# A change to a kernel

A Trainium2 kernel in Tile. Each change is traced through the code before it is run; then its result is given, and at the end why.

## The inputs

From the reference program:

~~~python
D_MODEL = 1024
BATCH = 1
SEQ = 256
DEPTH = 1
N_HEADS = 8
HEAD_DIM = 64
ATTN_WIDTH = N_HEADS * HEAD_DIM
MOBA_BLOCK = 256
MOBA_TOPK = 3
Q_CHUNK = 64
ROPE_THETA = 500000.0
ROT_DIM = HEAD_DIM // 4
CONV_GROUPS = 8
CONV_WIDTH = 512
CONV_K = 3
D_FF = 2816
FFN_CONV_K = 3
GATE_WIDTH = 2 * D_MODEL
IN_WIDTH = 3 * ATTN_WIDTH + 3 * CONV_WIDTH + GATE_WIDTH
DEEPNORM_ALPHA = (2.0 * DEPTH) ** 0.25
DEEPNORM_BETA = (8.0 * DEPTH) ** -0.25
LN_EPS = 1e-5
kernel_name = "hybrid_moba_shortconv_convffn_deepnorm"
_drawn_inputs = setup_inputs
def setup_inputs(seed: int = 0) -> dict:
    key = jax.random.key(seed)
    ks = jax.random.split(key, 16)
    f32 = jnp.float32
    nrm = lambda k, shape, s: jax.random.normal(k, shape, f32) * s
    return {
        "x": jax.random.normal(ks[0], (BATCH, SEQ, D_MODEL), f32),
        "positions": jnp.broadcast_to(jnp.arange(SEQ, dtype=jnp.int32), (BATCH, SEQ)),
        "w_in": nrm(ks[1], (DEPTH, D_MODEL, IN_WIDTH), D_MODEL ** -0.5),
        "b_gate": nrm(ks[2], (DEPTH, GATE_WIDTH), 0.1),
        "w_attn_out": nrm(ks[3], (DEPTH, ATTN_WIDTH, D_MODEL), ATTN_WIDTH ** -0.5),
        "conv_w_mix": nrm(ks[4], (DEPTH, CONV_K, CONV_WIDTH), CONV_K ** -0.5),
        "w_conv_out": nrm(ks[5], (DEPTH, CONV_WIDTH, D_MODEL), CONV_WIDTH ** -0.5),
        "w_o": nrm(ks[6], (DEPTH, D_MODEL, D_MODEL), DEEPNORM_BETA * D_MODEL ** -0.5),
        "ln1_g": 1.0 + nrm(ks[7], (DEPTH, D_MODEL), 0.02),
        "ln1_b": nrm(ks[8], (DEPTH, D_MODEL), 0.02),
        "w_up": nrm(ks[9], (DEPTH, D_MODEL, 2 * D_FF), D_MODEL ** -0.5),
        "conv_w_ffn": nrm(ks[10], (DEPTH, FFN_CONV_K, 2 * D_FF), FFN_CONV_K ** -0.5),
        "w_down": nrm(ks[11], (DEPTH, D_FF, D_MODEL), DEEPNORM_BETA * D_FF ** -0.5),
        "ln2_g": 1.0 + nrm(ks[12], (DEPTH, D_MODEL), 0.02),
        "ln2_b": nrm(ks[13], (DEPTH, D_MODEL), 0.02),
    }
def setup_inputs(seed=0):
    import zlib
    import numpy as np
    out = dict(_drawn_inputs(seed))
    spreads = {}
    factors = {'b_gate': 5.188, 'ln1_g': 2.749, 'ln1_b': 2.867, 'ln2_g': 2.891, 'ln2_b': 2.747}
    for name, (base, spread) in spreads.items():
        noise = np.random.default_rng([zlib.crc32(name.encode()), seed]).standard_normal(out[name].shape)
        drawn = base * np.exp(spread * noise) if base else spread * noise
        out[name] = __import__('jax').numpy.asarray(drawn.astype(out[name].dtype))
    for name, factor in factors.items():
        out[name] = (out[name] * factor).astype(out[name].dtype)
    return out
~~~

## The kernel

This version passes the check below. Parts that the changes do not touch are left out, as marked.

~~~python
import math
from contextlib import ExitStack
import concourse.bass as bass
import concourse.tile as tile
from concourse import mybir
from concourse._compat import with_exitstack
F32 = mybir.dt.float32
F32R = mybir.dt.float32r
BF16 = mybir.dt.bfloat16
I32 = mybir.dt.int32
AF = mybir.ActivationFunctionType
ALU = mybir.AluOpType
P = 128
S = 256
D = 1024
KT = D // P
H = 8
HD = 64
AW = 512
CW = 512
DFF = 2816
NP = DFF // P
ALPHA = 2.0 ** 0.25
EPS = 1e-5
SCALE = 1.0 / math.sqrt(HD)
NEG = -1e30
INV_FREQ = [1.0, 0.1939227432012558, 0.03760603070259094, 0.007292664609849453,
            0.0014142135623842478, 0.00027424818836152554, 5.318295734468848e-05,
            1.0313385246263351e-05]
TWO_PI = 6.283185307179586
PI_LO = 3.1415925
MAGIC = 12582912.0
def two_pi_parts(n, bits):
    parts, rest = [], TWO_PI
    for _ in range(n):
        e = math.floor(math.log2(rest))
        q = 2.0 ** (e - bits + 1)
        c = math.floor(rest / q) * q
        parts.append(c)
        rest -= c
    parts.append(rest)
    return parts
CHUNK = 1024
PIECES = {c: (0, 512, 1024) for c in (1, 3)}
ACT_ISSUES = ((1, 0), (1, 512))
OFF_V, OFF_B, OFF_C, OFF_H, OFF_G = 2 * AW, 3 * AW, 3 * AW + CW, 3 * AW + 2 * CW, 3 * AW + 3 * CW
TAIL = 8
GATES = ((0, 0), (1, 0), (0, 1), (1, 1))
GROUPS = NP // 2
def ffn_order():
    order = []
    for c in range(1, GROUPS):
        order.append(("u", c))
        if c in DOWN_AFTER:
            order.append(("d", DOWN_AFTER.index(c)))
    done = sum(kind == "d" for kind, _ in order)
    return order + [("d", d) for d in range(done, GROUPS)]
DOWN_AFTER = (3, 5, 7, 9)
FFN_ORDER = ffn_order()
def plan():
    chunks, units, first = [], [], {}
    def chunk(*us):
        for k, n, blocks in us:
            assert k * n in (S, CHUNK)
            chunks.append([len(units)])
            units.append((len(units), 0, k, n, blocks))
    def mark(name):
        first[name] = len(units)
    def cols(w, c0):
        chunk(*[(8, P, [(w, 0, 8, c0 + u * P, c0 + (u + 1) * P)]) for u in range(2)])
    def rows(w, k):
        chunk(*[(1, D, [(w, k + u, k + u + 1, 0, D)]) for u in range(2)])
    mark("qk")
    for k in range(KT):
        chunk((1, S, [("xT", k, k + 1, 0, S)]), (2, 512, [("w_in", k, k + 1, 0, 1024)]))
    def wide(w, c0):
        for half in range(2):
            chunk(*[(2, 512, [(w, k, k + 2, c0, c0 + 512)]) for k in (4 * half, 4 * half + 2)])
    for off in (OFF_B, OFF_H, OFF_C, OFF_V):
        mark(off)
        wide("w_in", off)
    for i, (branch, half) in enumerate(GATES):
        mark(("g", i))
        wide("w_in", OFF_G + branch * D + half * 512)
    for nm in ("co", "ao"):
        for half in range(2):
            mark((nm, half))
            chunk(*[(2, 512, [(nm, k, k + 2, half * 512, half * 512 + 512)]) for k in (0, 2)])
    mark("wo")
    for k in range(0, 8, 2):
        rows("w_o", k)
    for kind, c in [("u", 0)] + FFN_ORDER:
        mark((kind, c))
        if kind == "d":
            rows("w_dn", 2 * c)
            continue
        for half in range(2):
            chunk(*[(2, 512, [("w_up", k, k + 1, c0, c0 + 256)
                              for k in (4 * half + 2 * u, 4 * half + 2 * u + 1)
                              for c0 in (256 * c, DFF + 256 * c)]) for u in range(2)])
    return chunks, units, first
def transfers(chunks, units):
    out, at = [], 0
    for c, us in enumerate(chunks):
        end = units[us[-1]][1] + units[us[-1]][2] * units[us[-1]][3]
        cuts = PIECES.get(c, (0, end))
        assert cuts[-1] == end
        out.append([])
        for a, b in zip(cuts, cuts[1:]):
            out[c].append((a, b, at))
            at += P * (b - a)
    return out
@with_exitstack
def layer_kernel(ctx: ExitStack, tc: tile.TileContext, x, wpack, cpack, b_gate, ln1_g, ln1_b, ln2_g, ln2_b, out):
    nc = tc.nc
    cst = ctx.enter_context(tc.tile_pool(name="cst", bufs=1))
    big = ctx.enter_context(tc.tile_pool(name="big", bufs=1))
    wp = ctx.enter_context(tc.tile_pool(name="wp", bufs=1))
    tmp = ctx.enter_context(tc.tile_pool(name="tmp", bufs=1))
    psum = ctx.enter_context(tc.tile_pool(name="psum", bufs=4, space=bass.MemoryType.PSUM))
    single = ExitStack()
    ps_pool = single.enter_context(tc.tile_pool(name="ps", bufs=4, space=bass.MemoryType.PSUM))
    ctx.enter_context(tc.manual_schedule())
    def acc_bank(name):
        return psum.tile([P, 512], F32, tag="acc", name=name)
    def ps_bank(name):
        return ps_pool.tile([P, 512], F32, tag="ps", name=name)
    def scratch(shape, name, bufs=None, tag="scr"):
        return tmp.tile(shape, F32, tag=tag, name=name, bufs=bufs or 5)
    RAW_BUFS, HL_BUFS, PR_BUFS = 6, 9, 4
    TURN = nc.sync
    chunks, plan_units, U = plan()
    blocks = transfers(chunks, plan_units)
    units = [dict(chunk=c, off=off, shape=(k, n), h=None, l=None) for c, off, k, n, _ in plan_units]
    raws = []
    TN = {}
    HOMES = {U["wo"]: ("xT", 0, 2), U["wo"] + 1: ("xT", 1, 2), U["u", 0] + 3: ("e8", 0, 1)}
    def issue_dma(c):
        while len(raws) <= c and len(raws) < len(chunks):
            i = len(raws)
            if i < U[OFF_B] and i % 2 == 0:
                t = scratch([P, S], f"x{i // 2}")
            else:
                t = wp.tile([P, CHUNK], F32, tag="raw", name=f"raw{i}", bufs=RAW_BUFS)
            raws.append(t)
            for a, b, off in blocks[i]:
                queue = nc.scalar if (i, a) in ACT_ISSUES else nc.sync
                queue.dma_start(t[:, a:b], wpack[off:off + P * (b - a)].rearrange("(p n) -> p n", p=P))
    def order_for(u):
        c = u + RAW_BUFS - 1
        issue_dma(max(c, min(2 * c - u, U[OFF_B] - 1)) if u < U[OFF_B] else c)
    def alloc(u, part, tag):
        k, n = units[u]["shape"]
        home = HOMES.get(u)
        if home:
            tag, i, count = home
            if (tag, "w") not in TN:
                TN[tag, "w"] = big.tile([P, 2 * count, CHUNK], F32R, tag=tag, name=f"w_{tag}")
            units[u][part] = TN[tag, "w"][:, 2 * i + (part == "l")].rearrange("p (k n) -> p k n", k=k)
            return
        units[u][part] = wp.tile([P, k, n], F32R, tag=tag, name=f"{tag}{u}", bufs=HL_BUFS)
        if u in SUMS:
            units[u]["+" + part] = ends_home(SUMS[u], part)
    SUMS = {U["d", GROUPS - TAIL // 2] + j: j for j in range(TAIL)}
    def ends_home(j, part):
        if j == 0:
            return tmp.tile([P, 512], F32R, tag="gb", name=f"end{part}", bufs=2)[:, 0:258]
        if "ends" not in TN:
            TN["ends"] = big.tile([P, TAIL - 1, 2, 272], F32R, tag="xT", name="ends")
        return TN["ends"][:, j - 1, int(part == "l"), 0:258]
    def split_start(u):
        order_for(u)
        alloc(u, "h", "wh")
        alloc(u, "l", "wl")
    def split_h(u):
        order_for(u)
        alloc(u, "h", "wh")
        nc.scalar.activation(units[u]["h"], raw_of(u), AF.Copy)
        if u in SUMS:
            j, end = SUMS[u], units[u]["+h"]
            nc.scalar.activation(scratch([P, 512], f"sum{j}"), raw_of(u)[:, 0, 512:1024], AF.Copy, accum_out=sums[:, j:j + 1])
            nc.scalar.activation(end[:, 0:256], raw_of(u)[:, 0, 768:1024], AF.Copy)
    def split_l(u):
        alloc(u, "l", "wl")
        nc.vector.tensor_tensor(units[u]["l"], raw_of(u), units[u]["h"].bitcast(F32), op=ALU.subtract)
        if u in SUMS:
            h, l, both = units[u]["+h"], units[u]["+l"], sums[:, SUMS[u]:SUMS[u] + 1].to_broadcast([P, 2])
            nc.vector.tensor_tensor(l[:, 0:256], raw_of(u)[:, 0, 768:1024], h[:, 0:256].bitcast(F32), op=ALU.subtract)
            nc.gpsimd.tensor_copy(h[:, 256:258], both)
            nc.gpsimd.tensor_tensor(l[:, 256:258], both, h[:, 256:258].bitcast(F32), op=ALU.subtract)
    def raw_of(u):
        un = units[u]
        k, n = un["shape"]
        return raws[un["chunk"]][:, un["off"]:un["off"] + k * n].rearrange("p (k n) -> p k n", k=k)
    def split_part(u, k0, k1, eng=None):
        un = units[u]
        hl_split(un["h"][:, k0:k1], un["l"][:, k0:k1], raw_of(u)[:, k0:k1], eng)
    def split(u, eng=None):
        if u < len(units) and units[u]["h"] is None:
            split_start(u)
            split_part(u, 0, units[u]["shape"][0], eng)
    def hl_split(h, l, src, eng=None):
        nc.scalar.activation(h, src, AF.Copy)
        (eng or nc.vector).tensor_tensor(l, src, h.bitcast(F32), op=ALU.subtract)
    ones = nc.const_aps.tensor(1.0, [P, P], BF16)
    sums = cst.tile([P, 64], F32, name="sums")
    mean = sums[:, TAIL + 2:TAIL + 6]
    ident = cst.tile([P, P], F32, name="ident")
    nc.gpsimd.memset(ident, 0.0)
    nc.gpsimd.affine_select(out=ident, in_=ident, compare_op=ALU.not_equal, fill=1.0, base=0,
                            pattern=[[-1, P]], channel_multiplier=1)
    issue_dma(3)
    warm = ps_bank("warm")
    def warm_up(n):
        for i in range(n):
            nc.tensor.matmul(warm[:, 0:P], ones, ones, start=True, stop=True)
    warm_up(32)
    mask = tmp.tile([P, 512], F32, tag="gb", name="mask", bufs=2)
    nc.gpsimd.memset(mask[:, 0:384], 0.0)
    nc.gpsimd.affine_select(out=mask[:, 256:384], in_=mask[:, 256:384], compare_op=ALU.is_ge, fill=NEG, base=0,
                            pattern=[[-1, P]], channel_multiplier=1)
    MASK = mask[:, 128:384]
    PCOL = [slice(0, 128), slice(128, 384)]
    neghalf = cst.tile([P, 1], F32, name="neghalf")
    nc.gpsimd.memset(neghalf, -0.5)
    neghalf2 = cst.tile([P, 1], F32, name="neghalf2")
    invf = cst.tile([P, 8], F32, name="invf")
    for i, f in enumerate(INV_FREQ):
        nc.gpsimd.memset(invf[:, i:i + 1], f)
    consts = cst.tile([P, 146], F32, name="consts")
    posi = consts[:, 144:146].bitcast(I32)
    xT = big.tile([P, KT, 2, S], F32R, tag="xT", name="xT")
    xh, xl = xT[:, :, 0], xT[:, :, 1]
    def w_ffn(tap, j):
        return consts[:, tap * 44 + j:tap * 44 + j + 1]
    def w_mix(tap, j):
        return consts[:, 132 + tap * 4 + j:133 + tap * 4 + j]
    cs = cst.tile([P, 2, 2, 8], F32, name="cs")
    RT = {}
    def rope_tables(step):
        if step == 0:
            posf = cst.tile([P, 2], F32, name="posf")
            nc.vector.tensor_copy(posf, posi)
            RT["a"] = cst.tile([P, 2, 8], F32, name="ang")
            nc.vector.tensor_tensor(RT["a"], posf[:, :, None].to_broadcast([P, 2, 8]),
                                    invf[:, None, :].to_broadcast([P, 2, 8]), op=ALU.mult)
            RT["n"] = cst.tile([P, 2, 2, 8], F32, name="nrev")
            RT["r"] = cst.tile([P, 2, 2, 8], F32, name="rrem")
# ... lines 249 to 254 left out
        elif step == 1:
            for f in range(2):
                nc.vector.scalar_tensor_tensor(r[:, f], n[:, f], -parts[0], ang, op0=ALU.mult, op1=ALU.add)
            for c in parts[1:3]:
                nc.vector.scalar_tensor_tensor(r, n, -c, r, op0=ALU.mult, op1=ALU.add)
        else:
            for c in parts[3:]:
                nc.vector.scalar_tensor_tensor(r, n, -c, r, op0=ALU.mult, op1=ALU.add)
# ... lines 263 to 265 left out
    def mm3(o, ah, al, bh, bl, start, stop):
        nc.tensor.matmul(o, ah, bh, start=start, stop=False)
        nc.tensor.matmul(o, ah, bl, start=False, stop=False)
        nc.tensor.matmul(o, al, bh, start=False, stop=stop)
    def unit_rows(u, k0, banks, ah, al, first, last, ts=(0, 1)):
        un = units[u]
        nk = un["shape"][0]
        for t in ts:
            for k in range(nk):
                mm3(banks[t], ah[:, k0 + k, t * P:(t + 1) * P], al[:, k0 + k, t * P:(t + 1) * P],
                    un["h"][:, k, :], un["l"][:, k, :], first and k == 0, last and k == nk - 1)
    def unit_cols(u, o, bh, bl, n0=0):
        un = units[u]
        nk = un["shape"][0]
        for k in range(nk):
            wh, wl = un["h"][:, k, n0:n0 + P], un["l"][:, k, n0:n0 + P]
            nc.tensor.matmul(o, wh, bh[:, k, :], start=k == 0, stop=False)
            nc.tensor.matmul(o, wh, bl[:, k, :], start=False, stop=False)
            nc.tensor.matmul(o, wl, bh[:, k, :], start=False, stop=k == nk - 1)
    def unit_cols_wide(u, bank, b):
        un = units[u]
        nk = un["h"].shape[1]
        for k in range(nk):
            nc.tensor.matmul(bank, un["h"][:, k, :], b[:, k].rearrange("p a s -> p (a s)"), start=k == 0, stop=False)
        for k in range(nk):
            nc.tensor.matmul(bank[:, 0:S], un["l"][:, k, :], b[:, k, 0], start=False, stop=k == nk - 1)
    LA = 4
    cur = {"u": 0}
    def ahead(u):
        for v in range(cur["u"], u + LA + 1):
            split(v)
        cur["u"] = max(cur["u"], u + LA + 1)
    QUADS = P // 32
    turned = ctx.enter_context(tc.tile_pool(name="turned", bufs=2, space=bass.MemoryType.DRAM))
    taps = [cst.tile([P, 2, S + 1], F32, name=f"tap{r}") for r in range(2)]
    second = tmp.tile([P, S + 1], F32, tag="z", name="second", bufs=1)
# ... lines 302 to 304 left out
    def rows_of(x):
        return x.rearrange("p (b i) -> p b i", i=32)
    def turn512(out, rows):
        nc.vector.transpose(out.rearrange("p q g i -> p g q i"), rows.rearrange("p (g q j) -> p g q j", g=4, j=32))
    qk = big.tile([P, 2, 2, AW], F32, tag="rows", name="qk")
    qks = big.tile([P, 2, QUADS, 2, 4, 32], F32, tag="x", name="qks")
    qkT = big.tile([P, 2, KT, S], F32R, tag="b16", name="qkT")
    vpt = big.tile([P, 3584], F32R, tag="c16", name="vpt")
    vp = vpt[:, 0:2048].rearrange("p (t g e d) -> p t g e d", t=2, g=4, e=4)
    PT = [vpt[:, 2048:3584].rearrange("p (a j n) -> p a j n", a=2, j=2)]
    aT = big.tile([P, 2, 4, S], F32R, tag="d8", name="aT")
    yT = big.tile([P, 2, 4, S], F32R, tag="e8", name="yT")
    def rope(t):
        xv = qk[:, t].rearrange("p a (h d) -> p (a h) d", d=HD)[:, :, 0:16].rearrange("p h (i f) -> p h i f", i=2)
        a = scratch([P, 16, 2, 8], f"ra{t}")
        b = scratch([P, 16, 2, 8], f"rb{t}")
        co = cs[:, 0, t][:, None, None, :].to_broadcast([P, 16, 2, 8])
        si = cs[:, 1, t][:, None, None, :].to_broadcast([P, 16, 2, 8])
        nc.vector.tensor_tensor(a, xv, co, op=ALU.mult)
        nc.vector.tensor_tensor(b, xv, si, op=ALU.mult)
        nc.vector.tensor_tensor(xv[:, :, 0, :], a[:, :, 0, :], b[:, :, 1, :], op=ALU.subtract)
        nc.vector.tensor_tensor(xv[:, :, 1, :], a[:, :, 1, :], b[:, :, 0, :], op=ALU.add)
    def qk_turn(t):
        for a in range(2):
            turn512(qks[:, t, :, a], qk[:, t, a])
    def qk_write(t):
        if t == 0:
            TN["qkd"] = turned.tile([P, 2, QUADS, 256], F32, tag="qk", name="qkd", bufs=1)
        for b in range(QUADS):
            nc.sync.dma_start(TN["qkd"].rearrange("(q j) t b r -> j t b q r", q=QUADS)[:, t, b],
                              qks[32 * b:32 * b + 32, t].rearrange("j q a g i -> j q (a g i)"))
    def qk_read():
        land = TN["qkl"] = big.tile([P, 2, QUADS, KT, 32], F32, tag="rows", name="qkl")
        nc.sync.dma_start(land.rearrange("p t b f i -> p (t b f i)"), TN["qkd"].rearrange("p t b r -> p (t b r)"))
    def qkl(n):
        return TN["qkl"].rearrange("p t b f i -> p f (t b) i")[:, 2 * n:2 * n + 2]
    def qk_part(a, n):
        return qkT[:, a, 2 * n:2 * n + 2, :].rearrange("p f (b i) -> p f b i", i=32)
    def qk_high(n):
        nc.scalar.activation(qk_part(0, n), qkl(n), AF.Copy)
    def qk_low(n):
        nc.vector.tensor_tensor(qk_part(1, n), qkl(n), qk_part(0, n).bitcast(F32), op=ALU.subtract)
    SB, SM, PR = {}, {}, {}
    def scores(ps):
        for p in ps:
            SB[p] = [ps_bank(f"s{p}_{j}") for j in range(2)]
        for p in ps:
            for t in range(2):
                n = (t + 1) * P
                if t == 0:
                    for a in range(2):
                        for j in range(2):
                            hs = slice(j * HD, (j + 1) * HD)
                            nc.tensor.matmul(SB[p][j][:, 0:256].rearrange("p (b n) -> p b n", b=2)[:, 0:2 - a],
                                             qkT[hs, a, p, 0:P], qkT[hs, 0:2 - a, 4 + p, 0:P], start=a == 0, stop=a == 1)
                    continue
                for a, b in ((0, 0), (0, 1), (1, 0)):
                    for j in range(2):
                        hs = slice(j * HD, (j + 1) * HD)
                        nc.tensor.matmul(SB[p][j][:, t * 256:t * 256 + n], qkT[hs, a, p, t * P:(t + 1) * P],
                                         qkT[hs, b, 4 + p, 0:n], start=a + b == 0, stop=a == 1)
    def low_scores(p):
        low = TN["sl", p] = scratch([P, 2, P], f"sl{p}")
        for j in range(2):
            nc.scalar.activation(low[:, j], SB[p][j][:, P:2 * P], AF.Copy)
        nc.gpsimd.affine_select(out=low, in_=low, compare_op=ALU.is_ge, fill=NEG, base=0, pattern=[[0, 2], [-1, P]],
                                channel_multiplier=1)
    def masked(p, t):
        if t == 0:
            SM[p] = (scratch([P, 2, 384], f"sm{p}", tag="pr", bufs=PR_BUFS),
                     tmp.tile([P, 16], F32, tag="st", name=f"st{p}", bufs=4))
        sm, st = SM[p]
        for j in range(2):
            nc.vector.tensor_tensor_reduce(
                out=sm[:, j, PCOL[t]], in0=SB[p][j][:, t * 256:t * 256 + P * (t + 1)], in1=MASK if t else TN["sl", p][:, j], scale=SCALE,
                scalar=-3.0e38, op0=ALU.add, op1=ALU.max, accum_out=st[:, 2 * t + j:2 * t + j + 1])
        if t == 1:
            nc.vector.tensor_scalar(st[:, 4:8], st[:, 0:4], -1.0, None, op0=ALU.mult)
    def exps(p):
        sm, st = SM[p]
        for t in range(2):
            for j in range(2):
                i = 2 * t + j
                nc.scalar.activation(sm[:, j, PCOL[t]], sm[:, j, PCOL[t]], AF.Exp, bias=st[:, 4 + i:5 + i],
                                     accum_out=st[:, 8 + i:9 + i])
        PR[p] = (sm, st)
    def normalize(p):
        pr, st = PR[p]
        for t in range(2):
            for j in range(2):
                i = 2 * t + j
                nc.scalar.activation(pr[:, j, PCOL[t]], pr[:, j, PCOL[t]], AF.Copy, scale=st[:, 12 + i:13 + i])
    def inverse(p):
        st = PR[p][1]
        nc.vector.reciprocal(st[:, 12:16], st[:, 8:12])
    def probs_turn(p):
        pr = PR[p][0]
        stg = scratch([P, QUADS, 6, 32], f"ps{p}", tag="ps", bufs=2)
        nc.vector.transpose(stg.rearrange("p q m i -> p m q i"),
                            pr.rearrange("p j n -> p (j n)").rearrange("p (m q i) -> p m q i", q=QUADS, i=32))
        TN["ps", p] = stg
    def probs_write(p):
        d = turned.tile([P, QUADS, 192], F32, tag="pt", name=f"pd{p}")
        TN["pd", p] = d
        nc.sync.dma_start(d, TN.pop(("ps", p)).rearrange("p q m i -> p q (m i)"))
    def probs_read(p):
        land = PR.pop(p)[0].rearrange("p j n -> p (j n)").rearrange("p (b m i) -> p b m i", b=QUADS, i=32)
        d = TN.pop(("pd", p))
        for q in range(QUADS):
            nc.sync.dma_start(land[32 * q:32 * q + 32].rearrange("j b m i -> j b (m i)"),
                              d.rearrange("(b j) q r -> j b q r", b=QUADS)[:, :, q])
        TN["pl", p] = land.rearrange("p b m i -> p m b i")
    def probs_part(p, a):
        return PT[p % 3][:, a].rearrange("p j (m b i) -> p (j m) b i", m=3, i=32)
    def probs_high(p):
        if 0 < p < 3:
            PT.append(big.tile([P, 2, 2, 384], F32R, tag=("x", "rows")[p - 1], name=f"PT{p}"))
        nc.scalar.activation(probs_part(p, 0), TN["pl", p], AF.Copy)
    def probs_low(p):
        nc.vector.tensor_tensor(probs_part(p, 1), TN.pop(("pl", p)), probs_part(p, 0).bitcast(F32), op=ALU.subtract)
    def attend(p):
        PR[p, "o"] = [ps_bank(f"av{p}_{j}") for j in range(2)]
        for j in range(2):
            b = PR[p, "o"][j]
            v = [vp[:, t, p, 2 * j:2 * j + 2].rearrange("p e d -> p (e d)") for t in range(2)]
            nc.tensor.matmul(b.rearrange("p (a q) -> p a q", a=2), v[0], PT[p % 3][:, :, j, 0:256], start=True, stop=False)
            nc.tensor.matmul(b.rearrange("p (a q) -> p a q", a=2)[:, :, 128:256], v[1], PT[p % 3][:, :, j, 256:384],
                             start=False, stop=True)
    def attend_act(p):
        PR[p, "c"] = scratch([P, 2, S], f"ac{p}")
        for j in range(2):
            hs, ls = slice(j * HD, (j + 1) * HD), slice((1 - j) * HD, (2 - j) * HD)
            nc.scalar.activation(PR[p, "c"][hs, 0], PR[p, "o"][j][hs, S:2 * S], AF.Copy)
            nc.scalar.activation(PR[p, "c"][hs, 1], PR[p, "o"][j][ls, 0:S], AF.Copy)
    def attend_dve(p):
        c = PR[p, "c"]
        for j in range(2):
            hs = slice(j * HD, (j + 1) * HD)
            nc.vector.tensor_tensor(c[hs, 0], PR[p, "o"][j][hs, 0:S], c[hs, 0], op=ALU.add)
        nc.gpsimd.tensor_tensor(c[:, 0], c[:, 0], c[:, 1], op=ALU.add)
    def attend_high(p):
        nc.scalar.activation(aT[:, 0, p, :], PR[p, "c"][:, 0], AF.Copy)
    def attend_low(p):
        nc.vector.tensor_tensor(aT[:, 1, p, :], PR.pop((p, "c"))[:, 0], aT[:, 0, p, :].bitcast(F32), op=ALU.subtract)
    tasks, ended, pending = [], {}, []
    QK_LATE = 3
    def task(name, needs, act=None, dve=None, cost=0.0, pe=None):
        tasks.append((name, needs, act, dve, cost, pe))
    def step(k, budget, ahead):
        now, more = [], True
        while more:
            more = False
            for t in list(tasks):
                name, needs, act, dve, cost, pe = t
                if any(n not in ended or ended[n] + lag > k for n, lag in needs):
                    continue
                if not pe and cost and (budget <= 0 or cost > budget + 0.3):
# ... lines 462 to 466 left out
                if pe:
                    pe()
                else:
                    now.append(t)
                break
# ... lines 472 to 478 left out
    def evac_rows(i, banks):
        for t in range(2):
            nc.scalar.activation(qk[:, t, i, :], banks[t], AF.Copy)
    def v_high(t):
        nc.scalar.activation(vp[:, t, :, 0:4:3], GB["v"][t].rearrange("p (g e d) -> p g e d", g=4, e=2), AF.Copy)
    def v_low(t):
        nc.vector.tensor_tensor(vp[:, t, :, 1:3], GB["v"][t].rearrange("p (g e d) -> p g e d", g=4, e=2),
                                vp[:, t, :, 0:4:3].bitcast(F32), op=ALU.subtract)
    C0 = U[OFF_B]
    def x_split(k):
        hl_split(xh[:, k, :], xl[:, k, :], raws[2 * k])
    def qk_split(k):
        if k < KT:
            x_split(k)
            u = U["qk"] + 2 * k + 1
            if k < 3:
                split_start(u)
                split_part(u, 0, 1)
                split_part(u, 1, 2)
            split(u)
    banks = [[acc_bank(f"{m}{t}") for t in range(2)] for m in "qk"]
    def qk_passes(k, m, ts, ps):
        un = units[U["qk"] + 2 * k + 1]
        wh, wl = un["h"][:, m, :], un["l"][:, m, :]
        for t in ts:
            for p in ps:
                nc.tensor.matmul(banks[m][t], (xl if p == 2 else xh)[:, k, t * P:(t + 1) * P], wl if p == 1 else wh,
                                 start=k == 0 and p == 0, stop=k == KT - 1 and p == 2)
    split_start(1)
    nc.sync.dma_start(consts, cpack)
# ... lines 509 to 518 left out
    qk_split(2)
    for k in range(1, KT):
        for m in range(2):
            if k >= KT - 2:
                split(C0 + 2 * (k - KT + 2) + m)
            qk_passes(k, m, (0, 1), (0, 1, 2))
            if k == KT - 1:
                evac_rows(m, banks[m])
        qk_split(k + 2)
# ... lines 528 to 530 left out
    CB = {}
    def conv_h_act():
        CB["h"] = [scratch([P, CW], f"ch{t}") for t in range(2)]
        for t in range(2):
            nc.scalar.activation(CB["h"][t], GB["h"][t], AF.Copy)
    def conv_z(t):
        z = CB["h"][t]
        nc.vector.tensor_tensor(z, GB["c"][t], z, op=ALU.mult)
        turn512(CB["s"][:, 0, t], z)
    def conv_b(t):
        if t == 0:
            CB["s"] = big.tile([P, 2, 2, QUADS, 4, 32], F32, tag="x", name="convs")
        turn512(CB["s"][:, 1, t], GB["b"][t])
    def conv_write(n):
        d = turned.tile([2, P, 512], F32, tag="cv", name=f"cvd{n}")
        CB["d", n] = d
        nc.sync.dma_start(d.rearrange("t p n -> p t n"), CB["s"][:, n].rearrange("p t q g i -> p t (q g i)"))
    def conv_read(n):
        if n == 1:
            CB["l"] = big.tile([P, 2, 2 * QUADS, 4, 32], F32, tag="rows", name="convl")
        dv = CB.pop(("d", n)).rearrange("t (b j) (q r) -> j (t b) q r", b=QUADS, q=QUADS)
        for q in range(QUADS):
            nc.sync.dma_start(CB["l"][32 * q:32 * q + 32, n].rearrange("j b g i -> j b (g i)"), dv[:, :, q])
    def mix_act(g):
        nc.scalar.activation(rows_of(taps[g % 2][:, 0, 1:S + 1]), CB["l"][:, 0, :, g], AF.Copy, scale=w_mix(0, g))
    def mix_dve(g):
        z, sec = CB["l"][:, 0, :, g], second
        nc.vector.scalar_tensor_tensor(rows_of(sec[:, 1:S + 1]), z, w_mix(1, g), rows_of(taps[g % 2][:, 0, 0:S]),
                                       op0=ALU.mult, op1=ALU.add)
        nc.vector.scalar_tensor_tensor(z, z, w_mix(2, g), rows_of(sec[:, 0:S]), op0=ALU.mult, op1=ALU.add)
    def mix_pool(g):
        z = CB["l"][:, 0, :, g]
        nc.gpsimd.tensor_tensor(z, z, CB["l"][:, 1, :, g], op=ALU.mult)
    def mix_high(h):
        nc.scalar.activation(yT[:, 0, 2 * h:2 * h + 2].rearrange("p g (b i) -> p g b i", i=32),
                             CB["l"][:, 0].rearrange("p b g i -> p g b i")[:, 2 * h:2 * h + 2], AF.Copy)
    def mix_low(h):
        part = [yT[:, a, 2 * h:2 * h + 2].rearrange("p g (b i) -> p g b i", i=32) for a in range(2)]
        nc.vector.tensor_tensor(part[1], CB["l"][:, 0].rearrange("p b g i -> p g b i")[:, 2 * h:2 * h + 2],
                                part[0].bitcast(F32), op=ALU.subtract)
    GB = {}
    gates = None
    def gate_bias(i):
        branch, half = GATES[i]
        GB["b", i] = tmp.tile([P, 512], F32, tag="gb", name=f"gb{i}", bufs=2)
        nc.sync.dma_start(GB["b", i], bass.AP(tensor=b_gate.tensor, offset=b_gate.offset + branch * D + half * 512,
                                              ap=[[0, P], [1, 512]]))
    def gate_dve(i, t):
        nc.vector.tensor_tensor(gates[:, i, t], GB["g", i][t], GB["b", i], op=ALU.add)
    def gate_act(i, t):
        nc.scalar.activation(gates[:, i, t], gates[:, i, t], AF.Sigmoid)
    def rope_turn(t):
        rope(t)
        qk_turn(t)
        qk_write(t)
    MX = {}
    def mix_conv(t, n):
        g = gates[:, 2 * n + 1, t]
        nc.vector.tensor_tensor(g, g, GB["co", t, n], op=ALU.mult)
    def mix_attn(t, n):
        g, c = gates[:, 2 * n, t], gates[:, 2 * n + 1, t]
        nc.vector.tensor_tensor(g, g, GB["ao", t, n], op=ALU.mult)
    def mix_add(t, n):
        g, c = gates[:, 2 * n, t], gates[:, 2 * n + 1, t]
        (nc.vector if t and n else nc.gpsimd).tensor_tensor(g, g, c, op=ALU.add)
    def mix_turn(t, n):
        g = gates[:, 2 * n, t]
        MX["s", t, n] = scratch([P, QUADS, 4, 32], f"ms{t}{n}")
        turn512(MX["s", t, n], g)
    def mix_write(t, n):
        MX["d", t, n] = turned.tile([P, 512], F32, tag="mx", name=f"md{t}{n}")
        nc.sync.dma_start(MX["d", t, n], MX.pop(("s", t, n)).rearrange("p q g i -> p (q g i)"))
    def mix_read(t, n):
        land = MX["l", t, n] = scratch([P, QUADS, 4, 32], f"ml{t}{n}")
        d = MX.pop(("d", t, n)).rearrange("(b j) (q r) -> j b q r", b=QUADS, q=QUADS)
        for q in range(QUADS):
            nc.sync.dma_start(land[32 * q:32 * q + 32].rearrange("j b g i -> j b (g i)"), d[:, :, q])
    def mT_part(a, t, n):
        return mT[:, a, 4 * n:4 * n + 4, t * P:(t + 1) * P].rearrange("p g (b i) -> p g b i", i=32)
    def mixed(t, n):
        nc.scalar.activation(mT_part(0, t, n), MX["l", t, n].rearrange("p b g i -> p g b i"), AF.Copy)
        nc.vector.tensor_tensor(mT_part(1, t, n), MX.pop(("l", t, n)).rearrange("p b g i -> p g b i"),
                                mT_part(0, t, n).bitcast(F32), op=ALU.subtract)
    def load_ln1(c, i):
        TN["ln1", c, i] = scratch([P, 512], f"ln1{c}{i}", tag="pr", bufs=PR_BUFS)
        g = (ln1_g, ln1_b)[i]
        nc.gpsimd.dma_start(TN["ln1", c, i], bass.AP(tensor=g.tensor, offset=g.offset + 512 * c, ap=[[0, P], [1, 512]]))
    def load_x(t):
        if t == 0:
            TN["x"] = big.tile([P, 2, D], F32, tag="x", name="xr")
        nc.sync.dma_start(TN["x"][:, t], x[0, t * P:(t + 1) * P])
    LATE = dict(cy=((0, 1), (4, 6)), ay=((2, 3), (5, 7)), ma=((2, 3), (5, 7)), mt=((3, 4), (6, 7)), mw=((4, 5), (7, 8)),
                mr=((5, 6), (8, 8)))
    def late_task(name, early, late=None):
        for t in range(2):
            for n in range(2):
                gate = [(("gg", 2 * n + (name == "cy"), t), 0)] if name in ("cy", "ay") else []
                task((name, t, n), [(("late", LATE[name][t][n]), 0)] + gate, early and (lambda t=t, n=n: early(t, n)),
                     late and (lambda t=t, n=n: late(t, n)))
# ... lines 630 to 653 left out
    task("br", [("bw", 2), (("qk", 0), 0), (("qk", 1), 0), (("qk", 2), 0), (("qk", 3), 0)], pe=lambda: conv_read(1))
    task(("x", 0), [(("at", 3), 1)], pe=lambda: load_x(0))
    task(("x", 1), [(("late", 10), 0)], pe=lambda: load_x(1))
    for c in range(2):
# ... lines 658 to 670 left out
    for p in range(4):
        task(("ph", p), [(("pr", p), 2)] + ([], [("zr", 1)], [(("yh", 0), 1), (("yh", 1), 1)], [(("at", 0), 1)])[p], None, lambda p=p: probs_high(p))
        task(("pl", p), [(("ph", p), 1)], None, lambda p=p: probs_low(p), 0.8)
        task(("at", p), [(("pl", p), 3), (("m", p % 2 + 2), 1)] + ([(("ad", p - 2), 1)] if p > 1 else []), pe=lambda p=p: attend(p))
        task(("ad", p), [(("at", p), 1)], lambda p=p: attend_act(p), lambda p=p: attend_dve(p), 0.7)
        task(("ah", p), [(("ad", p), 1)], lambda p=p: attend_high(p), lambda p=p: attend_low(p), 0.33)
    for i in range(4):
        task(("gb", i), [(("m", 3), 2)] if i == 1 else [(("gs", i - 2, 1), 2)] if i else [("gb", 1)], pe=lambda i=i: gate_bias(i))
        for t in range(2):
            task(("gs", i, t), [(("g", i), 1), (("gb", i), 1), ("s1", 0)], None, lambda i=i, t=t: gate_dve(i, t), 0.6)
# ... lines 681 to 689 left out
    def mid_ahead(k):
        la = LA + max(0, min(2, (k - 8) // 4))
        while done["h"] < min(k + la + 2, MID):
            split_h(C0 + done["h"])
            done["h"] += 1
        while done["l"] < min(k + la + 1, MID):
            split_l(C0 + done["l"])
            done["l"] += 1
    def mid_slot(k, budget=1.6):
        step(k, budget, mid_ahead)
    ended["start"] = 0
    MID = U["co", 0] + 8 - C0
    for nm, off in (("b", OFF_B), ("h", OFF_H), ("c", OFF_C), ("v", OFF_V)):
        GB[nm] = [acc_bank(f"{nm}{t}") for t in range(2)]
        for c in range(4):
            u = U[off] + c
            unit_rows(u, 2 * c, GB[nm], xh, xl, c == 0, c == 3)
            if c == 3:
                ended["g" + nm] = u - C0
            mid_slot(u - C0)
    gates = big.tile([P, 4, 2, 512], F32, tag="b16", name="gates")
    for i in range(4):
        GB["g", i] = [acc_bank(f"g{i}{t}") for t in range(2)]
        ended["g0", i] = U["g", i] - C0
        for c in range(4):
            u = U["g", i] + c
            unit_rows(u, 2 * c, GB["g", i], xh, xl, c == 0, c == 3)
            if c == 3:
                ended["g", i] = u - C0
            mid_slot(u - C0)
    mT = big.tile([P, 2, KT, S], F32R, tag="c16", name="mT")
    Y0 = U["co", 0] - C0
    SPLITS = {2: (9,), 3: (10,), 4: (11,), 5: (12, 13), 6: (14,), 7: (15,), 8: (16, 17), 9: (18, 19), 10: (20,)}
    def late_ahead(k):
        mid_ahead(k)
        for j in SPLITS.get(k - Y0, ()):
            split_h(U["co", 0] - 1 + j)
        for j in SPLITS.get(k - Y0, ()):
            split_l(U["co", 0] - 1 + j)
    def late_slot(k):
        ended["late", k - Y0] = k
        step(k, 9, late_ahead)
    k = Y0
    while done["l"] < done["h"]:
        split_l(C0 + done["l"])
        done["l"] += 1
    OUTPUTS = [(nm, 0, n) for nm in ("co", "ao") for n in range(2)] + [(nm, 1, n) for n in range(2) for nm in ("co", "ao")]
    for nm, t, n in OUTPUTS:
        src = yT if nm == "co" else aT
        bank = GB[nm, t, n] = (acc_bank if nm == "co" else ps_bank)(f"{nm}{t}{n}")
        for c in range(2):
            unit_rows(U[nm, n] + c, 2 * c, {t: bank}, src[:, 0], src[:, 1], c == 0, c == 1, ts=(t,))
        ended[nm, t, n] = k
        late_slot(k)
        k += 1
    def norm_stats(r, stats, pieces):
        mv = tmp.tile([P, 4], F32, tag="mv", name="mv", bufs=4)
        nc.vector.bn_aggr(mv[:, 0:2], stats[:, 0:pieces, :])
        nc.gpsimd.tensor_tensor(mv[:, 3:4], mv[:, 1:2], neghalf, op=ALU.pow)
        return mv
    def norm_apply(o, r, mv, g, b):
        nc.vector.scalar_tensor_tensor(o, r, mv[:, 0:1], g, op0=ALU.subtract, op1=ALU.mult)
        nc.vector.scalar_tensor_tensor(o, o, mv[:, 3:4], b, op0=ALU.mult, op1=ALU.add)
    def norm_second(r, mv, ln, cs):
        nc.vector.scalar_tensor_tensor(r[:, cs], r[:, cs], mv[:, 3:4], ln[:, 1, cs], op0=ALU.mult, op1=ALU.add)
    def norm_first(r, mv, ln, cs):
        nc.vector.scalar_tensor_tensor(r[:, cs], r[:, cs], mv[:, 0:1], ln[:, 0, cs], op0=ALU.subtract, op1=ALU.mult)
    x1 = big.tile([P, 2, D], F32, tag="d8", name="x1")
    x1T = big.tile([P, KT, 2, S], F32R, tag="xT", name="x1T")
    def residual(t, nh, bank, res, r, stats, piece, c0, c1):
        nc.vector.scalar_tensor_tensor(r[:, c0:c1], res[:, t, c0:c1], ALPHA, bank[:, c0 - nh * 512:c1 - nh * 512],
                                       op0=ALU.mult, op1=ALU.add)
        nc.vector.bn_stats(stats[:, piece, :], r[:, c0:c1])
        if piece == 0:
            nc.vector.tensor_scalar(stats[:, 0, 2:3], stats[:, 0, 2:3], EPS * D, None, op0=ALU.add)
    def norm1(t, r, stats):
        mv = norm_stats(r, stats, 2)
        for c in range(2):
            cc = slice(c * 512, (c + 1) * 512)
            norm_apply(x1[:, t, cc], r[:, cc], mv, TN["ln1", c, 0], TN["ln1", c, 1])
    def wo_rows(ks, t, banks, nhs=(0, 1)):
        for ps in ((0, 1), (2,)):
            for k in ks:
                un = units[U["wo"] + k]
                for nh in nhs:
                    for p in ps:
                        nc.tensor.matmul(banks[nh], mT[:, p // 2, k, t * P:(t + 1) * P],
                                         un["hl"[p % 2]][:, 0, nh * 512:(nh + 1) * 512],
                                         start=k == 0 and p == 0, stop=k == 7 and p == 2)
    xr = TN["x"]
    r1 = [xr[:, t] for t in range(2)]
    st1 = [tmp.tile([P, 4, 6], F32, tag="stats", name=f"stats{t}", bufs=2) for t in range(2)]
    banks = [acc_bank(f"o0{nh}") for nh in range(2)]
    for c in range(4):
        wo_rows((2 * c, 2 * c + 1), 0, banks)
        late_slot(k)
        k += 1
    for nh in range(2):
        residual(0, nh, banks[nh], xr, r1[0], st1[0], nh, nh * 512, nh * 512 + 512)
    mv = norm_stats(r1[0], st1[0], 2)
    halves = [slice(0, 512), slice(512, D)]
    for c, cc in enumerate(halves):
        nc.vector.scalar_tensor_tensor(x1[:, 0, cc], r1[0][:, cc], mv[:, 0:1], TN["ln1", c, 0], op0=ALU.subtract, op1=ALU.mult)
    mixed(1, 1)
    for c, cc in enumerate(halves):
        nc.vector.scalar_tensor_tensor(x1[:, 0, cc], x1[:, 0, cc], mv[:, 3:4], TN["ln1", c, 1], op0=ALU.mult, op1=ALU.add)
    nc.scalar.activation(neghalf2, neghalf, AF.Silu)
    banks = [acc_bank(f"o1{nh}") for nh in range(2)]
    for c in range(2):
        wo_rows((2 * c, 2 * c + 1), 1, banks)
        if c == 0:
            split(U["u", 0] + 1)
            split(U["u", 0] + 2)
        else:
            split(U["u", 0] + 3)
        step(k, 9, lambda k: None)
        k += 1
    step(k, 9, lambda k: None)
    assert not tasks, [t[0] for t in tasks]
    wo_rows(range(4, 8), 1, banks, (0,))
    def x1_transpose(t, cs=(0, 1)):
        for c in cs:
            b = ps_bank(f"x1t{t}{c}")
            for j in range(4):
                nc.tensor.transpose(b[:, j * P:(j + 1) * P], x1[:, t, (4 * c + j) * P:(4 * c + j + 1) * P], ident)
            hl_split(x1T[:, 4 * c:4 * c + 4, 0, t * P:(t + 1) * P], x1T[:, 4 * c:4 * c + 4, 1, t * P:(t + 1) * P],
                     b.rearrange("p (j t) -> p j t", j=4))
    def load_ln2():
        TN["ln2"] = big.tile([P, 2, D], F32, tag="e8", name="ln2")
        for i, g in enumerate((ln2_g, ln2_b)):
            nc.gpsimd.dma_start(TN["ln2"][:, i, :], bass.AP(tensor=g.tensor, offset=g.offset, ap=[[0, P], [1, D]]))
    FT = {}
    def f_tile(i):
        g = i // 8
        if g not in FT:
            FT[g] = big.tile([P, 8, 2, S], F32R, tag=("b16", "c16", "b16")[g], name=f"f{g}")
        return FT[g][:, i % 8]
    stg = big.tile([P, 2, 2, QUADS, 4, 32], F32, tag="rows", name="stg")
    uts = big.tile([P, 2, 2 * QUADS, 4, 32], F32, tag="x", name="uts")
    UT, FF, DR, reads = {}, {}, {}, {}
    def exchange(c):
        d = turned.tile([2, P, 512], F32, tag="u", name=f"ud{c}")
        UT[c] = uts[:, c % 2]
        DR[c] = d
        TURN.dma_start(d.rearrange("t p n -> p t n"), stg[:, c % 2].rearrange("p t q g i -> p t (q g i)"))
    def collect(c):
        dv = DR.pop(c).rearrange("t (b j) (q r) -> j (t b) q r", b=QUADS, q=QUADS)
        for q in range(QUADS):
            TURN.dma_start(UT[c][32 * q:32 * q + 32].rearrange("j b g i -> j b (g i)"), dv[:, :, q])
    def unit_of(i, a):
        return UT[i // 2][:, :, 2 * a + i % 2, :]
    def conv_act(i, a):
        j = a * NP + i
        nc.scalar.activation(rows_of(taps[i % 2][:, a, 1:S + 1]), unit_of(i, a), AF.Copy, scale=w_ffn(0, j))
    def conv_dve(i, a):
        j = a * NP + i
        first, sec = taps[i % 2][:, a], second
        if a == 0:
            FF["c", i] = scratch([P, 2, S], f"fc{i}", tag="pr", bufs=PR_BUFS)
        nc.vector.scalar_tensor_tensor(rows_of(sec[:, 1:S + 1]), unit_of(i, a), w_ffn(1, j), rows_of(first[:, 0:S]),
                                       op0=ALU.mult, op1=ALU.add)
        nc.vector.scalar_tensor_tensor(rows_of(FF["c", i][:, a]), unit_of(i, a), w_ffn(2, j), rows_of(sec[:, 0:S]),
                                       op0=ALU.mult, op1=ALU.add)
    def glu_act(i):
        FF["s", i] = scratch([P, S], f"fs{i}")
        nc.scalar.activation(FF["s", i], FF["c", i][:, 0], AF.Silu)
    def glu_dve(i):
        FF["f", i] = scratch([P, S], f"ff{i}")
        nc.gpsimd.tensor_tensor(FF["f", i], FF.pop(("s", i)), FF.pop(("c", i))[:, 1], op=ALU.mult)
    def high_act(i):
        nc.scalar.activation(f_tile(i)[:, 0, :], FF["f", i], AF.Copy)
    def low_dve(i):
        ft = f_tile(i)
        nc.vector.tensor_tensor(ft[:, 1, :], FF.pop(("f", i)), ft[:, 0, :].bitcast(F32), op=ALU.subtract)
    def take(k, budget):
        out, used = [], set()
        for item in list(pending):
            if budget > 0 and item[0] <= k and item[1] not in used:
                used.add(item[1])
                out.append(item)
                pending.remove(item)
                budget -= item[2]
        return out
    def release(c, at):
        for e in range(2):
            i = 2 * c + e
            for a in range(2):
                pending.append((at, i, 1.0, lambda i=i, a=a: conv_act(i, a), lambda i=i, a=a: conv_dve(i, a)))
            pending.append((at, i, 0.45, lambda i=i: glu_act(i), lambda i=i: glu_dve(i)))
            pending.append((at, i, 0.45, lambda i=i: high_act(i), lambda i=i: low_dve(i)))
    residual(1, 0, banks[0], xr, r1[1], st1[1], 0, 0, 512)
    x1_transpose(0)
# ... lines 882 to 886 left out
    def up0_rows(t):
        bank = acc_bank("up0_1") if t else ps_bank("up0_0")
        for c in range(4):
            if t == 0 and c == 3:
                x1_transpose(1, (0,))
            unit_rows(u0 + c, 2 * c, {t: bank}, x1T[:, :, 0], x1T[:, :, 1], c == 0, c == 3, ts=(t,))
        return bank
    b0 = up0_rows(0)
    x1_transpose(1, (1,))
    turn512(stg[:, 0, 0], b0)
    for v in range(4, 8):
        split(u0 + v)
    cur["u"] = u0 + 8
    b1 = up0_rows(1)
    turn512(stg[:, 0, 1], b1)
    exchange(0)
    reads[0] = 0
    release(0, 4)
    single.close()
    pairs = ctx.enter_context(tc.tile_pool(name="pairs", bufs=2, space=bass.MemoryType.PSUM))
    def ps_pair(name):
        return pairs.tile([P, 2, 512], F32, tag="pair", name=name)
    dacc = [[acc_bank(f"d{t}{nh}") for nh in range(2)] for t in range(2)]
    def down(i, ts=(0, 1), nhs=(0, 1)):
        un = units[U["d", i // 2] + i % 2]
        ft = f_tile(i)
        for t in ts:
            for nh in nhs:
                mm3(dacc[t][nh], ft[:, 0, t * P:(t + 1) * P], ft[:, 1, t * P:(t + 1) * P],
                    un["h"][:, 0, nh * 512:(nh + 1) * 512], un["l"][:, 0, nh * 512:(nh + 1) * 512],
                    i == 0, i == NP - 1 or (t == 1 and nh == 1 and i == NP - TAIL - 1))
    def down_part(i, bank, c):
        un = units[U["d", i // 2] + i % 2]
        fh, fl = (f_tile(i)[:, a, P:2 * P] for a in range(2))
        n = 258 if c == 3 else 256
        wh, wl = (un["+" + part] if c == 3 else un[part][:, 0, c * 256:(c + 1) * 256] for part in "hl")
        for a, b in ((fh, wh), (fh, wl), (fl, wh)):
            nc.tensor.matmul(bank[:, 0:n], a, b, start=False, stop=i == NP - 1 and a is fl, skip_group_check=True)
    seq = []
    for kind, c in FFN_ORDER:
        if kind == "u":
            seq += [("u", (c, h), U["u", c] + h) for h in range(4)]
        else:
            seq += [("d" if 2 * c < NP - TAIL else "t", 2 * c + e, U["d", c] + e) for e in range(2)]
    done = {"h": cur["u"] - seq[0][2], "l": cur["u"] - seq[0][2]}
    def slot(k, budget=1.5):
# ... lines 933 to 935 left out
        for item in items:
            item[3]()
        la = LA if k < 20 else LA + 1
        while done["h"] < min(len(seq), k + la + 2):
            split_h(seq[done["h"]][2])
# ... lines 941 to 948 left out
    for k, (kind, i, u) in enumerate(seq[:tail_from]):
        if k == LN2_AT:
            load_ln2()
        if kind == "u":
            c, h = i
            if h == 0:
                pair = ps_pair(f"up{c}")
            unit_rows(u, 2 * h, [pair[:, 0], pair[:, 1]], x1T[:, :, 0], x1T[:, :, 1], h == 0, h == 3)
            if h == 3:
                turn512(stg[:, c % 2, 0], pair[:, 0])
                turn512(stg[:, c % 2, 1], pair[:, 1])
                exchange(c)
                reads[k + 2] = c
                release(c, k + 5)
        else:
            down(i)
        slot(k, 0.5 if kind == "u" and i[1] == 3 else 1.5)
    ln2 = TN["ln2"]
    last = {}
    def finish(t):
        r = x1[:, t]
        stats = tmp.tile([P, 4, 6], F32, tag="stats", name=f"rstats{t}", bufs=2)
        if t == 0:
# ... lines 972 to 975 left out
            for c in range(2, 4):
                last[c] = ps_pair(f"e{c}")[:, 0]
                nc.vector.scalar_tensor_tensor(last[c][:, 0:256], x1[:, 1, c * 256:c * 256 + 256], ALPHA,
                                               dacc[1][1][:, c * 256 - 512:c * 256 - 256], op0=ALU.mult, op1=ALU.add)
                nc.scalar.activation(scratch([P, 256], f"half{c}"), last[c][:, 0:256], AF.Copy,
                                     accum_out=sums[:, TAIL + c - 2:TAIL + c - 1])
            nc.vector.tensor_tensor(last[3][:, 256:258], sums[:, TAIL:TAIL + 1].to_broadcast([P, 2]),
                                    sums[:, TAIL + 1:TAIL + 2].to_broadcast([P, 2]), op=ALU.add)
            for nh in range(2):
                residual(t, nh, dacc[t][nh], x1, r, stats, nh, nh * 512, nh * 512 + 512)
        else:
            for i in range(NP - TAIL, NP):
                down(i, (t,), (0,))
# ... lines 989 to 992 left out
            for c in (3, 2):
# ... lines 994 to 997 left out
                if c == 3:
                    nc.vector.scalar_tensor_tensor(mean[:, 3:4], last[3][:, 256:257], 1.0 / D, mean[:, 2:3], op0=ALU.mult, op1=ALU.add)
                    norm_first(r, mean[:, 3:4], ln2, slice(0, 512))
                    nc.vector.scalar_tensor_tensor(r[:, cc], last[c][:, 0:256], mean[:, 3:4], ln2[:, 0, cc], op0=ALU.subtract, op1=ALU.mult)
        mv = norm_stats(r, stats, 2 if t == 0 else 4)
        if t == 0:
            for c in range(2):
# ... lines 1005 to 1015 left out
_INS = ['x', 'b_gate', 'ln1_g', 'ln1_b', 'ln2_g', 'ln2_b']
def packed(inputs):
    import numpy as np
    f = {k: np.asarray(v) for k, v in inputs.items()}
    mats = dict(xT=f["x"][0].T, w_in=f["w_in"][0], ao=f["w_attn_out"][0], co=f["w_conv_out"][0], w_o=f["w_o"][0],
                w_up=f["w_up"][0], w_dn=f["w_down"][0])
    chunks, units, _ = plan()
    rows = np.zeros((len(chunks), P, CHUNK), np.float32)
    for c, off, k, n, blocks in units:
        for w, k0, k1, c0, c1 in blocks:
# ... lines 1026 to 1033 left out
def kernel(**inputs):
# ... lines 1035 to 1039 left out
    for name, a in {**{n: np.ascontiguousarray(inputs[n]) for n in _INS}, **packed(inputs)}.items():
        arrays[f"in_{name}"] = a
        aps[name] = nc.dram_tensor(f"in_{name}", a.shape, mybir.dt.from_np(a.dtype), kind="ExternalInput").ap()
    o = nc.dram_tensor("out_0", (1, S, D), F32, kind="ExternalOutput").ap()
# ... lines 1044 to 1048 left out
~~~

## The check

Each version is built for the chip and then run in the instruction-level simulator with its race detector on. The run must end, and the outputs must be finite and agree with the reference within bounds. A version can fail by a data race, a semaphore race, a deadlock, NaN or inf, wrong values, a read of memory that it has not written, or a refusal by the build. The simulator fills memory that was never written with NaN and refuses most reads of bytes that still belong to an earlier tile. Tile gives a tile its slot at its first write; tiles of one tag take their slots in the order in which the code first writes them, while other ready work may be reordered; a deadlock over slots is found when the kernel is built.

## Change 1, to the kernel above

~~~diff
--- before.py
+++ after.py
@@ -47,6 +47,7 @@
 TAIL = 8
 GATES = ((0, 0), (1, 0), (0, 1), (1, 1))
 GROUPS = NP // 2
+STEP = 4
 def ffn_order():
     order = []
     for c in range(1, GROUPS):
@@ -158,7 +159,9 @@
                 TN[tag, "w"] = big.tile([P, 2 * count, CHUNK], F32R, tag=tag, name=f"w_{tag}")
             units[u][part] = TN[tag, "w"][:, 2 * i + (part == "l")].rearrange("p (k n) -> p k n", k=k)
             return
-        units[u][part] = wp.tile([P, k, n], F32R, tag=tag, name=f"{tag}{u}", bufs=HL_BUFS)
+        home = wp.tile([P, CHUNK + 32], F32R, tag=tag, name=f"{tag}{u}", bufs=HL_BUFS)
+        at = STEP * ((u if part == "h" else 5 * u + 3) % 8) if u >= U["u", 1] else 0
+        units[u][part] = home[:, at:at + k * n].rearrange("p (k n) -> p k n", k=k)
         if u in SUMS:
             units[u]["+" + part] = ends_home(SUMS[u], part)
     SUMS = {U["d", GROUPS - TAIL // 2] + j: j for j in range(TAIL)}
@@ -399,7 +402,7 @@
         nc.vector.reciprocal(st[:, 12:16], st[:, 8:12])
     def probs_turn(p):
         pr = PR[p][0]
-        stg = scratch([P, QUADS, 6, 32], f"ps{p}", tag="ps", bufs=2)
+        stg = scratch([P, QUADS, 6, 32], f"ps{p}", tag="ps", bufs=1)
         nc.vector.transpose(stg.rearrange("p q m i -> p m q i"),
                             pr.rearrange("p j n -> p (j n)").rearrange("p (m q i) -> p m q i", q=QUADS, i=32))
         TN["ps", p] = stg
@@ -755,7 +758,7 @@
     def norm_first(r, mv, ln, cs):
         nc.vector.scalar_tensor_tensor(r[:, cs], r[:, cs], mv[:, 0:1], ln[:, 0, cs], op0=ALU.subtract, op1=ALU.mult)
     x1 = big.tile([P, 2, D], F32, tag="d8", name="x1")
-    x1T = big.tile([P, KT, 2, S], F32R, tag="xT", name="x1T")
+    x1T = big.tile([P, KT, 2, S + STEP], F32R, tag="xT", name="x1T")[:, :, :, 0:S]
     def residual(t, nh, bank, res, r, stats, piece, c0, c1):
         nc.vector.scalar_tensor_tensor(r[:, c0:c1], res[:, t, c0:c1], ALPHA, bank[:, c0 - nh * 512:c1 - nh * 512],
                                        op0=ALU.mult, op1=ALU.add)
~~~

### Trace

1. The hunks in order.
 - `STEP = 4` is a new module constant.
 - `alloc` takes a `[P, CHUNK + 32]` tile from tag `wh` or `wl` (9 slots each) and hands out a view `at` elements in.
 - `probs_turn` lowers tag `ps` in pool `tmp` from 2 slots to 1.
 - `x1T` becomes a `[P, 8, 2, 260]` tile on tag `xT`, sliced to 256 columns. No PSUM bank and no explicit semaphore changes.

2. Does the view in `alloc` stay inside its tile? For `h`, `at = 4 * (u % 8)`, and for `l`, `4 * ((5u + 3) % 8)`, so the largest is 28. Each unit reaching `alloc` has `k * n` of 1024: shape (2, 512) or (1, 1024). The (1, 256) units are the x pieces, handled without `alloc`; the calls use `2 * k + 1`, `C0 + ...` or later units. The end is 28 + 1024 = 1052, below 1056. Before `U["u", 1]`, `at` is 0. That key exists because `FFN_ORDER` opens with `("u", 1)` and `plan` marks it.

3. Does any consumer need a tile object rather than a view? `split_l` calls `.bitcast(F32)` on the view, and `hl_split` does so on a further slice. `HOMES` units already hand out `TN[tag, "w"][:, ...].rearrange(...)`, and those go through the same splits. `unit_rows`, `wo_rows`, `down` and `down_part` only index `[:, k, ...]`. The name `home` is reused after its earlier branch has returned. Rows of 512 remain contiguous, and `at` is a multiple of 16 bytes, so the element alignment rule in the Trainium skill's SBUF page holds.

4. Are the pad elements read? Each split writes the entire view, normally on ScalarE for `h` and VectorE for `l`, and each matmul reads only through that view. Up to 32 elements per slot stay unwritten and unread. The NaN fill there cannot escape.

5. Does `x1T` still work with row pitch 260? Writers use `x1T[:, 4 * c:4 * c + 4, 0, t * P:(t + 1) * P]`, columns 0 to 255. Readers take `x1T[:, :, 0]` and then `[:, k, t * P:(t + 1) * P]`: 128 contiguous elements. A merge of `a` and `s` would fail on this pitch, and `unit_cols_wide` contains `rearrange("p a s -> p (a s)")`. Is it used for x1T? `plan` gives the FFN's up units shape (2, 512), whose 512-wide rows could not be its stationary operand, and `cols` in `plan` has no printed caller. The printed uses are `unit_rows`. That suspicion does not develop.

6. Space: 18 slots grow by 128 bytes, 2304 in all. Tag `xT` was 8 * 2 * 256 * 4 = 16384 and is now 16640, adding 256; `w_xT` (16384) and `ends` (15232) fit within it. Tag `ps` gives back 4 * 6 * 32 * 4 = 3072. The net is minus 512 bytes, and 4224 is 132 * 32, so it needs no extra rounding.

7. Does one `ps` slot starve? `probs_turn(p)` writes the slot on VectorE; `probs_write(p)` reads it by a DMA on `nc.sync` and drops the handle. For p = 1 the transpose must wait for the DMA of p = 0; likewise 2 on 1 and 3 on 2. Tile generates that wait, so the reuse is not a race. `probs_read` lands in the `pr` tile, so it does not hold `ps`.

8. Can that wait form a cycle? The DMA sits on the sync queue behind weight loads from `issue_dma`. In `mid_ahead`, `split_h(u)` asks for chunk u + 5, which reuses the raw slot of u - 1; `split_l(u - 1)` follows in the same call. If the write of p is emitted before the turn of p + 1, earlier loads depend on VectorE work already ahead of that turn, and no cycle arises. A cycle needs turn p + 1 placed before the write of p together with a preceding load waiting on later VectorE work.

9. The tasks issuing turns and writes are in left-out lines 658 to 670, and `step` is partly left out. The visible budget of 1.6 and per-step gating spread probability tasks over p, but do not prove the order. This stays a possible deadlock, not a shown one.

10. Weighing: the views, pitch and space all close. The riskiest new access is the second `probs_turn` into the only `ps` slot; the release is the DMA in `probs_write`, which takes `TN.pop(("ps", p))` and needs no later turn. No printed line puts two turns before a write. The forecast is a pass, with a slot deadlock as the main alternative.

Verdict before the run: it passes the check (chance of passing: 83 in 100).

### Result

The version passed the check. It also gave the right result on a Trainium2 chip.

## Why change 1 passed

A near version deadlocked:

~~~text
DeadlockException: Deadlock detected!
Tile wl66_1619 (needed by I-1620, InstTensorTensor from kernel.py::188) is waiting for a slot of tag 'wl' of pool 'wp' (bufs=8); all of that tag's slots are held by wl58_1463, wl59_1495, wl60_1497, wl61_1524, wl62_1551, wl63_1593, wl64_1595, wl65_1617.
Tile raw72_1634 (needed by I-1635, InstDMACopy from kernel.py::149) is waiting for a slot of tag 'raw' of pool 'wp' (bufs=6); all of that tag's slots are held by raw66_1520, raw67_1547, raw68_1585, raw69_1589, raw70_1609, raw71_1613.
If the tiles on a line above must be live at the same time, raise bufs= for their tag or give some of them another tag.
[cut]
~~~

From that version to this one:

~~~diff
--- before.py
+++ after.py
@@ -160,5 +160,5 @@
             units[u][part] = TN[tag, "w"][:, 2 * i + (part == "l")].rearrange("p (k n) -> p k n", k=k)
             return
-        home = wp.tile([P, CHUNK + 32], F32R, tag=tag, name=f"{tag}{u}", bufs=HL_BUFS - (part == "l"))
+        home = wp.tile([P, CHUNK + 32], F32R, tag=tag, name=f"{tag}{u}", bufs=HL_BUFS)
         at = STEP * ((u if part == "h" else 5 * u + 3) % 8) if u >= U["u", 1] else 0
         units[u][part] = home[:, at:at + k * n].rearrange("p (k n) -> p k n", k=k)
@@ -403,5 +403,5 @@
     def probs_turn(p):
         pr = PR[p][0]
-        stg = scratch([P, QUADS, 6, 32], f"ps{p}", tag="ps", bufs=2)
+        stg = scratch([P, QUADS, 6, 32], f"ps{p}", tag="ps", bufs=1)
         nc.vector.transpose(stg.rearrange("p q m i -> p m q i"),
                             pr.rearrange("p j n -> p (j n)").rearrange("p (m q i) -> p m q i", q=QUADS, i=32))
~~~

The easiest break was not the single `ps` slot but the depth of `wl`, whose allocation this change rewrites.

`units` numbers the `w_o` units 56 to 63 and the first up units 64 to 67; `HOMES` takes 56, 57 and 67 out of the pool. `SPLITS` entry `9: (18, 19)` splits 65 and 66 after `wo_rows((2, 3), 0)`, while units 58 to 63 still await the `t = 1` passes, and 64 and 65 the up matmuls. So wl58 to wl66 must be live together: nine tiles, which `bufs=HL_BUFS` (9) supplies; wl55, the ninth before wl66, was last read by late slot 7.

The near version wrote `HL_BUFS - (part == "l")`, eight for `wl`. Its message matches: wl66 waits and wl58 to wl65 hold every slot. Likely the cycle closes because the later `mixed` subtractions, which feed the `t = 1` matmuls releasing wl58, queue on VectorE behind I-1620; the cut message does not name that pair. raw72 waits on raw66, whose split cannot finish either: a consequence.

The rule, from the code and message: where a tile's last reader waits on work queued behind a later write of the same tag, the slots must cover every tile from the first through that write that is still live at that write. The 32 pad elements and `at` do not alter these lifetimes.

The trace in hindsight. The forecast was right. Steps 2, 3 and 6 closed the views and the space; recounted, 2304 + 256 - 3072 = -512 bytes, and 28 + 1024 = 1052 stays under 1056. The trace never counted how many `wl` tiles are live, so the tightest margin, nine tiles in nine slots, went unseen; steps 1 and 6 only give slot counts ("9 slots each", "18 slots"). Steps 8 and 9 looked for a slot cycle in `ps`, and step 9 rested on left-out lines 658 to 670 and part of `step`. The pass settles that doubt: one `ps` slot builds without deadlock. The chip run gave the right result as well.

To carry over. When a change rewrites the allocation of a rotating weight tag, count the tiles written before the oldest one's last matmul, including splits issued ahead for the next phase, and compare that count with `bufs`.
